# A change to a kernel

A Trainium2 kernel in Tile for eight cores. Each change is traced through the code before it is run; then its result is given, and at the end why.

## The inputs

From the reference program:

~~~python
D_MODEL = 1024
BATCH = 1
SEQ = 256
DEPTH = 2
N_EVEN = (DEPTH + 1) // 2
N_ODD = DEPTH // 2
HEAD_DIM = 64
N_HEADS = D_MODEL // HEAD_DIM
N_KV_HEADS = 4
GROUP = N_HEADS // N_KV_HEADS
Q_WIDTH = N_HEADS * HEAD_DIM
KV_WIDTH = N_KV_HEADS * HEAD_DIM
QKV_WIDTH = Q_WIDTH + 2 * KV_WIDTH
WINDOW = 128
BLOCK = 128
NEG_INF = -1e30
POOL_WINDOWS = (2, 4, 8, 16)
N_POOL_GROUPS = len(POOL_WINDOWS)
POOL_GROUP_DIM = D_MODEL // N_POOL_GROUPS
D_FF = 2816
N_EXPERTS = 8
TOP_K = 2
D_FF_EXPERT = 3584
RMS_EPS = 1e-5
kernel_name = "hybrid_swa_sink_alibi_pool_moe_trunk"
_drawn_inputs = setup_float32
def setup_float32(seed: int = 0) -> dict:
    key = jax.random.key(0)
    ks = jax.random.split(key, 24)
    f32 = jnp.float32
    nrm = lambda k, shape, scale: jax.random.normal(k, shape, f32) * scale
    gain = lambda k, shape: 1.0 + 0.05 * jax.random.normal(k, shape, f32)
    return {
        "x": jax.random.normal(ks[0], (BATCH, SEQ, D_MODEL), f32),
        "attn_norm": gain(ks[1], (N_EVEN, D_MODEL)),
        "attn_w_qkv": nrm(ks[2], (N_EVEN, D_MODEL, QKV_WIDTH), D_MODEL ** -0.5),
        "attn_sinks": nrm(ks[3], (N_EVEN, N_HEADS), 0.5),
        "attn_w_o": nrm(ks[4], (N_EVEN, Q_WIDTH, D_MODEL), Q_WIDTH ** -0.5),
        "ffn_norm": gain(ks[5], (N_EVEN, D_MODEL)),
        "ffn_w_gate": nrm(ks[6], (N_EVEN, D_MODEL, D_FF), D_MODEL ** -0.5),
        "ffn_w_up": nrm(ks[7], (N_EVEN, D_MODEL, D_FF), D_MODEL ** -0.5),
        "ffn_w_down": nrm(ks[8], (N_EVEN, D_FF, D_MODEL), D_FF ** -0.5),
        "pool_norm": gain(ks[9], (N_ODD, D_MODEL)),
        "pool_w": nrm(ks[10], (N_ODD, N_POOL_GROUPS, POOL_GROUP_DIM, POOL_GROUP_DIM), POOL_GROUP_DIM ** -0.5),
        "pool_scale": gain(ks[11], (N_ODD, D_MODEL)),
        "moe_norm": gain(ks[12], (N_ODD, D_MODEL)),
        "moe_w_router": nrm(ks[13], (N_ODD, D_MODEL, N_EXPERTS), D_MODEL ** -0.5),
        "moe_w_gate": nrm(ks[14], (N_ODD, N_EXPERTS, D_MODEL, D_FF_EXPERT), D_MODEL ** -0.5),
        "moe_w_up": nrm(ks[15], (N_ODD, N_EXPERTS, D_MODEL, D_FF_EXPERT), D_MODEL ** -0.5),
        "moe_w_down": nrm(ks[16], (N_ODD, N_EXPERTS, D_FF_EXPERT, D_MODEL), D_FF_EXPERT ** -0.5),
        "final_norm": gain(ks[17], (D_MODEL,)),
    }
def setup_float32(seed=0):
    import zlib
    import numpy as np
    out = dict(_drawn_inputs(seed))
    spreads = {}
    factors = {}
    for name, (base, spread) in spreads.items():
        noise = np.random.default_rng([zlib.crc32(name.encode()), seed]).standard_normal(out[name].shape)
        drawn = base * np.exp(spread * noise) if base else spread * noise
        out[name] = __import__('jax').numpy.asarray(drawn.astype(out[name].dtype))
    for name, factor in factors.items():
        out[name] = (out[name] * factor).astype(out[name].dtype)
    return out
def setup_inputs():
    return {k: jnp.asarray(v).astype(jnp.bfloat16) for k, v in setup_float32(0).items()}
~~~

## The kernel

This version passes the check below.

~~~python
import numpy as np
import ml_dtypes
from concourse import mybir
import concourse.bass as bass
A3 = ("core_a", "core_b", "hbm")
G8 = [list(range(8))]
BF = mybir.dt.bfloat16
F32 = mybir.dt.float32
I32 = mybir.dt.int32
AF = mybir.ActivationFunctionType
OP = mybir.AluOpType
AX = mybir.AxisListType
EPS = 1e-5
REG = ((0, 128), (130, 256))
SCW = 387
def input_shard_spec():
    return {
        "attn_sinks": (None, A3),
        "attn_w_o": (None, None, A3),
        "ffn_w_gate": (None, None, A3),
        "ffn_w_up": (None, None, A3),
        "ffn_w_down": (None, A3, None),
        "moe_w_gate": (None, A3, None, None),
        "moe_w_up": (None, A3, None, None),
        "moe_w_down": (None, A3, None, None),
    }
def _tables():
    q = np.arange(128)[:, None]
    dist = np.zeros((128, SCW), np.float32)
    for b, (c0, n) in enumerate(REG):
        d = b * 128 + q - np.arange(n)[None, :]
        dist[:, c0 : c0 + n] = np.where((d >= 0) & (d < 128), d, 1e33)
    slopes = np.exp2(-8.0 * np.arange(1, 17) / 16).astype(np.float32)
    core = np.zeros((8, 128, 4), np.float32)
    hi = slopes.astype(ml_dtypes.bfloat16).astype(np.float32)
    mix = np.zeros((8, 48, 4, 32), np.float32)
    for r in range(8):
        for hh in range(2):
            core[r, :, 2 * hh] = -hi[2 * r + hh]
            core[r, :, 2 * hh + 1] = hi[2 * r + hh] - slopes[2 * r + hh]
        for g, w in enumerate((2, 4, 8, 16)):
            for t in range(32):
                tok = 32 * r + t
                for j in range(min(w, tok + 1)):
                    mix[r, 16 + t - j, g, t] += 1.0 / min(tok + 1, w)
                mix[r, 16 + t, g, t] -= 1.0
    bf = np.zeros((128, 4, 128), np.float32)
    bf[:, 0, :] = np.eye(128)
    bf[:, 1, :] = np.triu(np.ones((128, 128)), 1)
    bf[:, 2:4, :] = np.arange(256).reshape(1, 2, 128)
    b16 = ml_dtypes.bfloat16
    return dist.astype(b16), core, bf.astype(b16), mix.reshape(8, 48, 128).astype(b16)
def kernel(tc, ins, outs):
    nc = tc.nc
    t_dist, t_core, t_bf, t_mix = _tables()
    d_dist = nc.inline_tensor(t_dist, name="t_dist")
    d_core = nc.inline_tensor(t_core, name="t_core")
    d_bf = nc.inline_tensor(t_bf, name="t_bf")
    d_mix = nc.inline_tensor(t_mix, name="t_mix")
    dve, act, pool, pe, sp_q = nc.vector, nc.scalar, nc.gpsimd, nc.tensor, nc.sync
    seq = []
    pin = tc.keep_in_program_order
    def exchange(dst, src, **kw):
        seq.append(0)
        with tc.collective(replica_groups=G8, shared_outs=[dst], sems=1, stream=f"e{len(seq)}") as cc:
            (r,) = cc.sems
            inc = cc.remote_dma_broadcast_einops(dst, src, remote_sem=r, **kw)
            cc.wait_inc(r, inc, acquire=[dst])
    def rsqrt(out, ms, pinned=True):
        n = out.shape[0]
        ln = act.activation(out=out, in_=ms, func=AF.Ln, bias=eps[0:n, :])
        if pinned:
            pin(ln)
        act.activation(out=out, in_=out, func=AF.Exp, scale=-0.5)
    with tc.sbuf_pool(name="keep", bufs=1) as kp, tc.psum_pool(name="ps", bufs=1) as pp:
        wg = kp.tile([128, 8, 3584], BF, name="wg")
        wu = kp.tile([128, 8, 3584], BF, name="wu")
        cbf = kp.tile([128, 4, 128], BF, name="cbf")
        gain = kp.tile([128, 40], F32, name="gain")
        onesm = kp.tile([128, 128], BF, name="onesm")
        ones1 = kp.tile([128, 128], BF, name="ones1")
        x3T = kp.tile([128, 8, 32], F32, name="x3T")
        eps = kp.tile([128, 1], F32, name="eps")
        ident = cbf[:, 0, :]
        G_FFN, G_POOL, G_MOE, G_FIN, G_SCALE = 0, 8, 16, 24, 32
        def ps(tag, shape, dt, name):
            return pp.tile(shape, dt, tag=tag, name=name)
        def warm(n, rhs):
            for _ in range(n):
                pin(pe.matmul(uqs[1][:, 1, :], lhsT=ones1[:], rhs=rhs, start=True, stop=True))
        def lnexp():
            pin(act.preload_act_table_set("natural_log_exp_and_others"))
        def silu():
            pin(act.preload_act_table_set("silu_and_others"))
        uqs = [ps("ch"[i], [128, 2, 256], F32, f"uq{i}") for i in range(2)]
        with tc.sbuf_pool(name="front", bufs=1) as fp:
            x_sb = fp.tile([128, 2, 1024], BF, name="x_sb", tag="T1")
            xv = ins["x"][0, :, :].rearrange("(t p) f -> p t f", p=128)
            for t in range(2):
                sp_q.dma_start(out=x_sb[:, t, :], in_=xv[:, t, :])
            act.dma_start(out=cbf[:, 0, :], in_=d_bf[:, 0, :])
            graw_a = fp.tile([8, 128], BF, name="graw_a")
            act.dma_start(out=graw_a[:], in_=ins["attn_norm"][0, :].rearrange("(k p) -> k p", p=128))
            wo = fp.tile([128, 8, 128], BF, name="wo")
            sp_q.dma_start(out=wo[:], in_=ins["attn_w_o"][0, :, :].rearrange("(p k) c -> p k c", p=128))
            pid = sp_q.partition_id()
            core = fp.tile([128, 4], F32, name="core")
            sp_q.dma_start(out=core[:], in_=d_core[bass.ds(pid, 1), :, :].rearrange("o p c -> (o p) c"))
            wqkv = fp.tile([128, 8, 320], BF, name="wqkv", tag="W6")
            wv_ = ins["attn_w_qkv"][0, :, :].rearrange("(k p) c -> p k c", p=128)
            sp_q.dma_start(out=wqkv[:, :, 0:128], in_=wv_[:, :, bass.ds(pid * 128, 128)])
            kcol = (pid // 2) * 64
            sp_q.dma_start(out=wqkv[:, :, 128:192], in_=wv_[:, :, bass.ds(kcol + 1024, 64)])
            sp_q.dma_start(out=wqkv[:, :, 256:320], in_=wv_[:, :, bass.ds(kcol + 1280, 64)])
            dist = fp.tile([128, SCW], BF, name="dist")
            pool.dma_start(out=dist[:], in_=d_dist[:, :])
            sink = fp.tile([128, 2], BF, name="sink")
            pool.dma_start(out=sink[:], in_=ins["attn_sinks"][0, :].partition_broadcast(128))
            g_raw = fp.tile([40, 128], BF, name="g_raw")
            for i, n in enumerate(["ffn_norm", "pool_norm", "moe_norm", "final_norm", "pool_scale"]):
                src = ins[n][:] if n == "final_norm" else ins[n][0, :]
                pool.dma_start(out=g_raw[8 * i : 8 * i + 8, :], in_=src.rearrange("(k p) -> k p", p=128))
            pid_pe = pe.partition_id()
            fg = fp.tile([128, 8, 352], BF, name="fg")
            fu = fp.tile([128, 8, 352], BF, name="fu")
            fd = fp.tile([128, 3, 1024], BF, name="fd")
            fuv = ins["ffn_w_up"][0, :, :].rearrange("(k p) c -> p k c", p=128)
            fgv = ins["ffn_w_gate"][0, :, :].rearrange("(k p) c -> p k c", p=128)
            for w, v_ in ((fu, fuv), (fg, fgv)):
                for k in range(0, 8, 4):
                    sp_q.dma_start(out=w[:, k : k + 4, :], in_=v_[:, k : k + 4, :])
            for c in range(2):
                sp_q.dma_start(out=fd[:, c, :], in_=ins["ffn_w_down"][0, c * 128 : (c + 1) * 128, :])
            sp_q.dma_start(out=fd[0:96, 2, :], in_=ins["ffn_w_down"][0, 256:352, :])
            mix = fp.tile([48, 4, 32], BF, name="mix")
            sp_q.dma_start(out=mix[:], in_=d_mix[bass.ds(pid, 1), :, :].rearrange("o p (g t) -> (o p) g t", g=4))
            wp = fp.tile([128, 4, 2, 256], BF, name="wp")
            pwv = ins["pool_w"][0, :, :, :].rearrange("g (c p) d -> p g c d", p=128)
            for g in range(0, 4, 2):
                sp_q.dma_start(out=wp[:, g : g + 2, :, :], in_=pwv[:, g : g + 2, :, :])
            wr = fp.tile([128, 8, 8], BF, name="wr")
            pool.dma_start(out=wr[:], in_=ins["moe_w_router"][0, :, :].rearrange("(k p) e -> p k e", p=128))
            pool.dma_start(out=cbf[:, 1:4, :], in_=d_bf[:, 1:4, :])
            mg = ins["moe_w_gate"][0, 0, :, :].rearrange("(k p) c -> p k c", p=128)
            mu = ins["moe_w_up"][0, 0, :, :].rearrange("(k p) c -> p k c", p=128)
            for j in range(7):
                for w, m_ in ((wg, mg), (wu, mu)):
                    for k in range(8):
                        sp_q.dma_start(out=w[:, k, j * 512 : (j + 1) * 512], in_=m_[:, k, j * 512 : (j + 1) * 512])
            wz = fp.tile([128, 256], BF, name="wz")
            dve.memset(ones1[:], 1.0)
            dve.memset(wz[:], 0.5)
            dve.memset(uqs[1][:], 0.0)
            warm(16, wz[:])
            dve.memset(eps[:], EPS)
            lnexp()
            dve.memset(onesm[:], 1.0 / 1024)
            dve.memset(uqs[0][:], 0.0)
            x1p_ = fp.tile([128, 8, 272], BF, name="x1p_")
            pool.memset(x1p_[:, :, 0:16], 0.0)
            snd = fp.tile([128, 2, 8, 4, 48], BF, name="snd")
            pool.memset(snd[:, :, 0, :, 0:16], 0.0)
            gpa = ps("g", [128, 8], BF, "gpa")
            pe.transpose(gpa[:], graw_a[:], cbf[0:8, 0, 0:8])
            gain_a = fp.tile([128, 8], F32, name="gain_a")
            dve.tensor_copy(out=gain_a[:], in_=gpa[:])
            diag = fp.tile([128, 4, 128], BF, name="diag")
            for i in range(4):
                dve.tensor_scalar(out=diag[:, i, :], in0=ident, scalar1=core[:, i : i + 1], scalar2=None, op0=OP.mult)
            ssq = fp.tile([128, 2], F32, name="ssq")
            rs = fp.tile([128, 2], F32, name="rs")
            junk = [fp.tile([128, 1024], BF, name=f"junk{t}") for t in range(2)]
            xn = fp.tile([128, 2, 1024], BF, name="xn", tag="T2")
            xnT = fp.tile([128, 8, 256], BF, name="xnT", tag="T3")
            act.activation(out=junk[0][:], in_=x_sb[:, 0, :], func=AF.Square, scale=1.0 / 32, accum_out=ssq[:, 0:1])
            dve.scalar_tensor_tensor(out=junk[1][:], in0=x_sb[:, 1, :], scalar=1.0 / 1024, in1=x_sb[:, 1, :], op0=OP.mult, op1=OP.mult, accum_out=ssq[:, 1:2])
            for t in range(2):
                rsqrt(rs[:, t : t + 1], ssq[:, t : t + 1], pinned=False)
                dve.tensor_scalar(out=xn[:, t, :], in0=x_sb[:, t, :], scalar1=rs[:, t : t + 1], scalar2=None, op0=OP.mult)
                xpa = ps("ab"[t], [128, 5, 128], BF, f"xpa{t}")
                xpb = ps("de"[t], [128, 3, 128], BF, f"xpb{t}")
                for k in range(8):
                    pe.transpose(xpa[:, k, :] if k < 5 else xpb[:, k - 5, :], xn[:, t, k * 128 : (k + 1) * 128], ident)
                warm(2 + t, wz[:])
                dve.tensor_tensor(out=xnT[:, 0:5, t * 128 : (t + 1) * 128], in0=xpa[:], in1=gain_a[:, 0:5].unsqueeze(2).to_broadcast([128, 5, 128]), op=OP.mult)
                for k in range(5, 8):
                    act.activation(out=xnT[:, k, t * 128 : (t + 1) * 128], in_=xpb[:, k - 5, :], func=AF.Copy, scale=gain_a[:, k : k + 1])
            dve.tensor_copy(out=wqkv[:, :, 192:256], in_=wqkv[:, :, 128:192])
            qp = ps("f", [128, 256], F32, "qp")
            kpp = ps("g", [128, 256], F32, "kpp")
            vp = ps("d", [128, 2, 64], F32, "vp")
            sps = [ps("ab"[hh], [128, SCW], F32, f"sp{hh}") for hh in range(2)]
            for hh in range(2):
                for i in range(2):
                    pe.matmul(sps[hh][:], lhsT=diag[:, 2 * hh + i, :], rhs=dist[:], start=(i == 0), stop=False)
                for c0, n in REG:
                    pe.matmul(sps[hh][:, c0 + n : c0 + n + 1], lhsT=ident, rhs=sink[:, hh : hh + 1], start=False, stop=False)
            for k in range(8):
                pe.matmul(qp[:], lhsT=wqkv[:, k, 0:128], rhs=xnT[:, k, :], start=(k == 0), stop=(k == 7))
            for k in range(8):
                pe.matmul(kpp[:], lhsT=wqkv[:, k, 128:256], rhs=xnT[:, k, :], start=(k == 0), stop=(k == 7))
            qT = fp.tile([128, 256], BF, name="qT")
            kT = fp.tile([128, 256], BF, name="kT")
            v = fp.tile([128, 2, 64], BF, name="v")
            act.activation(out=qT[:], in_=qp[:], func=AF.Copy, scale=0.125)
            dve.tensor_copy(out=kT[:], in_=kpp[:])
            for t in range(2):
                for k in range(8):
                    pe.matmul(vp[:, t, :], lhsT=xnT[:, k, t * 128 : (t + 1) * 128], rhs=wqkv[:, k, 256:320], start=(k == 0), stop=(k == 7))
            act.copy(out=v[:], in_=vp[:])
            m = fp.tile([128, 2, 2], F32, name="m")
            den = fp.tile([128, 2, 2], F32, name="den")
            oT = fp.tile([128, 256], BF, name="oT")
            for hh in range(2):
                lo = 64 * hh
                sp = sps[hh]
                p = fp.tile([128, SCW], BF, name=f"p{hh}")
                pb = fp.tile([128, 384], BF, name=f"pb{hh}")
                for b, (c0, n) in enumerate(REG):
                    pe.matmul(sp[:, c0 : c0 + n], lhsT=qT[lo : lo + 64, b * 128 : (b + 1) * 128], rhs=kT[lo : lo + 64, 0:n], start=False, stop=(b == 1))
                for b, (c0, n) in enumerate(REG):
                    dve.tensor_reduce(out=m[:, hh, b : b + 1], in_=sp[:, c0 : c0 + n + 1], axis=AX.X, op=OP.max, negate=True)
                    act.activation(out=p[:, c0 : c0 + n + 1], in_=sp[:, c0 : c0 + n + 1], func=AF.Exp, bias=m[:, hh, b : b + 1], accum_out=den[:, hh, b : b + 1])
                dve.reciprocal(out=den[:, hh, :], in_=den[:, hh, :])
                for b, (c0, n) in enumerate(REG):
                    dve.tensor_scalar(out=pb[:, 128 * b : 128 * b + n], in0=p[:, c0 : c0 + n], scalar1=den[:, hh, b : b + 1], scalar2=None, op0=OP.mult)
                ptp = ps("ed"[hh], [128, 3, 128], BF, f"ptp{hh}")
                for i in range(3):
                    pe.transpose(ptp[:, i, :], pb[:, i * 128 : (i + 1) * 128], ident)
                pT = fp.tile([128, 3, 128], BF, name=f"pT{hh}")
                dve.tensor_copy(out=pT[:], in_=ptp[:])
                op_ = ps("fg"[hh], [128, 256], F32, f"op{hh}")
                pe.matmul(op_[lo : lo + 64, 0:128], lhsT=v[:, 0, :], rhs=pT[:, 0, :], start=True, stop=True)
                pe.matmul(op_[lo : lo + 64, 128:256], lhsT=v[:, 0, :], rhs=pT[:, 1, :], start=True, stop=False)
                pe.matmul(op_[lo : lo + 64, 128:256], lhsT=v[:, 1, :], rhs=pT[:, 2, :], start=False, stop=True)
                act.copy(out=oT[lo : lo + 64, :], in_=op_[lo : lo + 64, :])
            oA = fp.tile([128, 8, 256], BF, name="oA", tag="T1b")
            exchange(oA[:], oT[:], repeat="R (a b) f -> S (R a) b f", sizes={"b": 8})
            xop = ps("d", [128, 2, 128], BF, "xop")
            for t in range(2):
                pe.transpose(xop[:, t, :], x_sb[:, t, bass.ds(pid_pe * 128, 128)], ident)
            xoT = fp.tile([128, 256], F32, name="xoT")
            act.copy(out=xoT[:], in_=xop[:].rearrange("p t c -> p (t c)"))
            gp = ps("e", [128, 40], BF, "gp")
            pe.transpose(gp[:], g_raw[:], cbf[0:40, 0, 0:40])
            dve.tensor_copy(out=gain[:], in_=gp[:])
            for w in (fu, fg):
                for k in range(8):
                    dve.tensor_scalar(out=w[:, k, :], in0=w[:, k, :], scalar1=gain[:, G_FFN + k : G_FFN + k + 1], scalar2=None, op0=OP.mult)
            warm(18, oT[:])
            x1p = ps("f", [128, 256], F32, "x1p")
            for r in range(8):
                pe.matmul(x1p[:], lhsT=wo[:, r, :], rhs=oA[:, r, :], start=(r == 0), stop=(r == 7))
            x1s = fp.tile([128, 256], BF, name="x1s")
            dve.tensor_tensor(out=x1s[:], in0=x1p[:], in1=xoT[:], op=OP.add)
            x1A = x1p_[:, :, 16:272]
            exchange(x1A, x1s[:], repeat="R p f -> S p R f")
            for g in range(4):
                for c in range(2):
                    pin(dve.tensor_scalar(out=wp[:, g, c, :], in0=wp[:, g, c, :], scalar1=gain[:, G_POOL + 2 * g + c : G_POOL + 2 * g + c + 1], scalar2=None, op0=OP.mult))
            wrf = fp.tile([128, 8, 8], F32, name="wrf")
            dve.tensor_tensor(out=wrf[:], in0=wr[:], in1=gain[:, G_MOE : G_MOE + 8].unsqueeze(2).to_broadcast([128, 8, 8]), op=OP.mult)
            warm(12, x1s[:])
            sq = fp.tile([128, 8, 256], BF, name="sq", tag="T3")
            act.activation(out=sq[:, 4:8, :], in_=x1A[:, 4:8, :], func=AF.Square)
            dve.tensor_tensor(out=sq[:, 0:4, :], in0=x1A[:, 0:4, :], in1=x1A[:, 0:4, :], op=OP.mult)
            MS = (128, 128, 96)
            gps = [ps(t_, [128, 256], F32, f"gp{i}")[:] for i, t_ in enumerate("bda")]
            ups = [uqs[0][:, 0, :], uqs[1][:, 0, :], ps("e", [128, 256], F32, "up2")[:]]
            msp = ps("g", [128, 256], F32, "msp")[:]
            rsb = fp.tile([128, 256], F32, name="rsb")
            aT = fp.tile([128, 3, 256], BF, name="aT")
            for c in range(3):
                M = MS[c]
                for w, o in ((fu, ups[c]), (fg, gps[c])):
                    for k in range(8):
                        pe.matmul(o[:M, :], lhsT=w[:, k, c * 128 : c * 128 + M], rhs=x1A[:, k, :], start=(k == 0), stop=(k == 7))
                    if c == 0 and w is fu:
                        for k in range(8):
                            pe.matmul(msp, lhsT=onesm[:], rhs=sq[:, k, :], start=(k == 0), stop=(k == 7))
                        rsqrt(rsb[:], msp)
                gs = fp.tile([128, 256], F32, name=f"gs{c}", tag=f"gs{c%2}")
                us = fp.tile([128, 256], F32, name=f"us{c}", tag=f"us{c%2}")
                dve.tensor_tensor(out=us[:M], in0=ups[c][:M], in1=rsb[:M], op=OP.mult)
                dve.tensor_tensor(out=gs[:M], in0=gps[c][:M], in1=rsb[:M], op=OP.mult)
                act.activation(out=gs[:M], in_=gs[:M], func=AF.Silu)
                dve.tensor_tensor(out=aT[:M, c, :], in0=gs[:M], in1=us[:M], op=OP.mult)
            rcv = fp.tile([128, 2, 8, 192], BF, name="rcv", tag="W6")
            dpt = {t_: ps(t_, [128, 256], F32, f"dp{t_}")[:] for t_ in "fgbdea"}
            dps = [dpt["f"], dpt["g"], uqs[0][:, 0, :], dpt["b"], uqs[1][:, 0, :], dpt["d"], dpt["e"], dpt["a"]]
            for k in range(8):
                dp = dps[k]
                for c in range(3):
                    pe.matmul(dp, lhsT=fd[: MS[c], c, k * 128 : (k + 1) * 128], rhs=aT[: MS[c], c, :], start=(c == 0), stop=(c == 2))
                h, kh = k // 4, k % 4
                src = dp.rearrange("p (s t) -> p s t", s=8)
                (dve.tensor_copy if k % 2 == 0 else act.copy)(out=snd[:, h, :, kh, 16:48], in_=src)
                if k % 2 == 1:
                    dve.tensor_copy(out=snd[:, h, 1:8, kh - 1 : kh + 1, 0:16], in_=snd[:, h, 0:7, kh - 1 : kh + 1, 32:48])
                if kh == 3:
                    exchange(rcv[:, h, :, :], snd[:, h, :, :, :].rearrange("p s k t -> p s (k t)"), rearrange="R p S f -> S p R f")
            lnexp()
            x2b = fp.tile([128, 8, 48], BF, name="x2b")
            sq2 = fp.tile([128, 8, 48], BF, name="sq2")
            x2o = fp.tile([128, 8, 32], F32, name="x2o")
            zb = fp.tile([48, 4, 256], BF, name="zb")
            mixs = fp.tile([48, 4, 32], BF, name="mixs")
            warm(14, aT[:, 1, :])
            ms2 = uqs[0][0:48, 1, 0:1]
            for h in range(2):
                x2p = ps("bd"[h], [128, 4, 48], F32, f"x2p{h}")
                if h == 1:
                    warm(3, aT[:, 1, :])
                pin(pe.matmul(x2p[:], lhsT=ident, rhs=x1p_[:, 4 * h : 4 * h + 4, bass.ds(pid_pe * 32, 48)], start=True, stop=False))
                for r in range(8):
                    pin(pe.matmul(x2p[:].rearrange("p k t -> p (k t)"), lhsT=ident, rhs=rcv[:, h, r, :], start=False, stop=(r == 7)))
                dve.tensor_copy(out=x2b[:, 4 * h : 4 * h + 4, :], in_=x2p[:])
                act.activation(out=sq2[:, 4 * h : 4 * h + 4, :], in_=x2b[:, 4 * h : 4 * h + 4, :], func=AF.Square)
                dve.tensor_copy(out=x2o[:, 4 * h : 4 * h + 4, :], in_=x2p[:, :, 16:48])
                for gg in range(2):
                    g = 2 * h + gg
                    z = ps("efga"[g], [48, 256], F32, f"z{g}")
                    for c in range(2):
                        pe.matmul(z[:], lhsT=x2b[:, 2 * g + c, :], rhs=wp[:, g, c, :], start=(c == 0), stop=(c == 1))
                    (dve.tensor_copy if gg == 0 else act.copy)(out=zb[:, g, :], in_=z[:])
                    if g == 2:
                        for k in range(8):
                            pin(pe.matmul(ms2, lhsT=sq2[:, k, :], rhs=onesm[:, 0:1], start=(k == 0), stop=(k == 7)))
            warm(3, aT[:, 1, :])
            rs2 = fp.tile([48, 1], F32, name="rs2")
            rsqrt(rs2[:], ms2)
            dve.tensor_scalar(out=mixs[:], in0=mix[:], scalar1=rs2[:], scalar2=None, op0=OP.mult)
            yp = ps("e", [128, 8, 32], F32, "yp")
            x3g = fp.tile([128, 8, 32], BF, name="x3g")
            sq3 = fp.tile([128, 8, 32], BF, name="sq3")
            for k in range(8):
                pe.matmul(yp[:, k, :], lhsT=zb[:, k // 2, (k % 2) * 128 : (k % 2) * 128 + 128], rhs=mixs[:, k // 2, :], start=True, stop=True)
            warm(6, aT[:, 1, :])
            dve.tensor_tensor(out=x3T[:], in0=yp[:], in1=gain[:, G_SCALE : G_SCALE + 8].unsqueeze(2).to_broadcast([128, 8, 32]), op=OP.mult)
            dve.tensor_tensor(out=x3T[:], in0=x3T[:], in1=x2o[:], op=OP.add)
            act.activation(out=sq3[:], in_=x3T[:], func=AF.Square)
            dve.tensor_tensor(out=x3g[:], in0=x3T[:], in1=gain[:, G_MOE : G_MOE + 8].unsqueeze(2).to_broadcast([128, 8, 32]), op=OP.mult)
            ms3 = ps("b", [32, 1], F32, "ms3")
            for k in range(8):
                pin(pe.matmul(ms3[:], lhsT=sq3[:, k, :], rhs=onesm[:, 0:1], start=(k == 0), stop=(k == 7)))
            rs3 = fp.tile([32, 1], F32, name="rs3")
            rsqrt(rs3[:], ms3[:])
            lgp = ps("g", [32, 8], F32, "lgp")
            for k in range(8):
                pin(pe.matmul(lgp[:], lhsT=x3T[:, k, :], rhs=wrf[:, k, :], start=(k == 0), stop=(k == 7)))
            lg = fp.tile([32, 8], F32, name="lg")
            m8 = fp.tile([32, 8], F32, name="m8")
            ex = fp.tile([32, 8], F32, name="ex")
            dsum = fp.tile([32, 1], F32, name="dsum")
            gates = fp.tile([32, 8, 2], F32, name="gates")
            pin(dve.tensor_scalar(out=lg[:], in0=lgp[:], scalar1=rs3[:], scalar2=None, op0=OP.mult))
            pin(dve.tensor_copy(out=gates[:, :, 1], in_=rs3[:].to_broadcast([32, 8])))
            pin(dve.max(out=m8[:], in_=lg[:]))
            pin(dve.tensor_scalar(out=ex[:], in0=lg[:], scalar1=m8[:, 0:1], scalar2=None, op0=OP.subtract))
            pin(act.activation(out=ex[:], in_=ex[:], func=AF.Exp))
            snd2 = fp.tile([32, 1024], BF, name="snd2", tag="T1")
            tps = [ps("f", [32, 5, 128], BF, "tp0"), ps("a", [32, 3, 128], BF, "tp1")]
            for i, (k0, n) in enumerate(((0, 5), (5, 3))):
                for k in range(n):
                    pin(pe.transpose(tps[i][:, k, :], x3g[:, k0 + k, :], ident))
            pin(dve.tensor_copy(out=snd2[:, 0:640], in_=tps[0][:].rearrange("p k f -> p (k f)")))
            pin(act.copy(out=snd2[:, 640:1024], in_=tps[1][:].rearrange("p k f -> p (k f)")))
            warm(16, aT[:, 1, :])
            pin(dve.scalar_tensor_tensor(out=ex[:], in0=lg[:], scalar=m8[:, 1:2], in1=ex[:], op0=OP.is_ge, op1=OP.mult, accum_out=dsum[:]))
            dve.reciprocal(out=dsum[:], in_=dsum[:])
            dve.tensor_scalar(out=gates[:, :, 0], in0=ex[:], scalar1=dsum[:], scalar2=None, op0=OP.mult)
            hA = kp.tile([128, 2, 1024], BF, name="hA")
            cer = kp.tile([128, 2, 2], F32, name="cer")
            exchange(hA[:], snd2[:], repeat="R (b p) f -> S (R p) b f", sizes={"b": 2})
            exchange(cer[:], gates[:], rearrange="R (b p) S a -> S (R p) b a", sizes={"b": 2})
            ce = cer[:, :, 0]
            silu()
        with tc.sbuf_pool(name="late", bufs=1, reuse_waits="tile") as lp:
            wdt = [lp.tile([128, 8 if i < 3 else 4, 1024], BF, name=f"wd{i}", tag=f"wd{i}") for i in range(4)]
            md = ins["moe_w_down"][0, 0, :, :].rearrange("(k p) c -> p k c", p=128)
            for h in range(4):
                for f in range(0, 28, 2):
                    nc.sync.dma_start(out=wdt[f // 8][:, f % 8 : f % 8 + 2, h * 256 : (h + 1) * 256], in_=md[:, f : f + 2, h * 256 : (h + 1) * 256])
            iota = cbf[:, 2:4, :].rearrange("p a c -> p (a c)")
            mask = lp.tile([128, 2], F32, name="mask")
            maskb = lp.tile([128, 2], BF, name="maskb")
            nc.vector.tensor_scalar(out=maskb[:], in0=ce, scalar1=0.0, scalar2=None, op0=OP.is_gt)
            nc.vector.scalar_tensor_tensor(out=mask[:], in0=ce, scalar=0.0, in1=cer[:, :, 1], op0=OP.is_gt, op1=OP.mult)
            pos = ps("a", [128, 3], F32, "pos")
            nc.tensor.matmul(pos[:, 2:3], lhsT=ones1[:], rhs=maskb[:, 0:1], start=True, stop=False)
            nc.tensor.matmul(pos[:, 2:3], lhsT=ones1[:], rhs=maskb[:, 1:2], start=False, stop=True)
            nc.tensor.matmul(pos[:, 0:1], lhsT=cbf[:, 1, :], rhs=maskb[:, 0:1], start=True, stop=True)
            nc.tensor.matmul(pos[:, 1:2], lhsT=cbf[:, 1, :], rhs=maskb[:, 1:2], start=True, stop=False)
            nc.tensor.matmul(pos[:, 1:2], lhsT=ones1[:], rhs=maskb[:, 0:1], start=False, stop=True)
            warm(6, cbf[:, 2:4, :].rearrange("p a c -> p (a c)"))
            cnt = lp.tile([128, 2], I32, name="cnt")
            nc.vector.tensor_scalar(out=cnt[:, 0:1], in0=pos[:, 2:3], scalar1=1.0, scalar2=None, op0=OP.max)
            poss = lp.tile([128, 3], F32, name="poss")
            nc.vector.tensor_copy(out=poss[:], in_=pos[:])
            S = lp.tile([128, 2, 256], BF, name="S")
            SW = lp.tile([128, 2, 256], BF, name="SW")
            for b in range(2):
                nc.vector.tensor_scalar(out=S[:, b, :], in0=iota, scalar1=poss[:, b : b + 1], scalar2=mask[:, b : b + 1], op0=OP.is_equal, op1=OP.mult)
            nE = nc.values_load(cnt[0:1, 0:1], engines=[nc.tensor.engine, nc.scalar.engine, nc.vector.engine], min_val=1, max_val=256)
            pr, pr2 = nc.tensor.shape_register(0), nc.tensor.shape_register(1)
            ar, vr = nc.scalar.shape_register(0), nc.vector.shape_register(0)
            nc.tensor.move_shape([pr], [[(1, nE)]])
            nc.tensor.move_shape([pr2], [[(1, ((nE + 127) // 256) * 255 + 1)]])
            nc.scalar.move_shape([ar], [[(1, nE), (256, 2)]])
            nc.vector.move_shape([vr], [[(1, nE), (256, 2)]])
            def mm(o, lhsT, rhs, reg, **kw):
                nc.tensor.matmul(o.shape_from_register(reg), lhsT=lhsT, rhs=rhs.shape_from_register(reg), **kw)
            hT = lp.tile([128, 8, 256], BF, name="hT")
            for i in range(4):
                hp = ps("defg"[i], [128, 2, 256], F32, f"hp{i}")
                for j in range(2):
                    k = 2 * i + j
                    for b in range(2):
                        mm(hp[:, j, :], hA[:, b, k * 128 : (k + 1) * 128], S[:, b, :], pr, start=(b == 0), stop=(b == 1))
                if i % 2 == 0:
                    nc.vector.tensor_copy(out=hT[:, 2 * i : 2 * i + 2, :].shape_from_register(vr), in_=hp[:].shape_from_register(vr))
                else:
                    nc.scalar.activation(out=hT[:, 2 * i : 2 * i + 2, :].shape_from_register(ar), in_=hp[:].shape_from_register(ar), func=AF.Copy)
            for b in range(2):
                nc.vector.tensor_scalar(out=SW[:, b, :], in0=iota, scalar1=poss[:, b : b + 1], scalar2=cer[:, b, 0:1], op0=OP.is_equal, op1=OP.mult)
            aE = lp.tile([128, 28, 256], BF, name="aE")
            St = lp.tile([128, 2, 8, 2, 16], BF, name="St")
            gqs = [ps("ab"[i], [128, 2, 256], F32, f"gq{i}") for i in range(2)]
            sils = [lp.tile([128, 2, 256], F32, name=f"sil{i}") for i in range(2)]
            for i in range(2):
                nc.gpsimd.memset(sils[i][:], 0.0)
            for j in range(14):
                gq, uq, sil = gqs[j % 2], uqs[j % 2], sils[j % 2]
                for w, o in ((wg, gq), (wu, uq)):
                    for i in range(2):
                        f = 2 * j + i
                        for k in range(8):
                            mm(o[:, i, :], w[:, k, f * 128 : (f + 1) * 128], hT[:, k, :], pr, start=(k == 0), stop=(k == 7))
                nc.scalar.activation(out=sil[:].shape_from_register(ar), in_=gq[:].shape_from_register(ar), func=AF.Silu)
                nc.vector.tensor_tensor(out=aE[:, 2 * j : 2 * j + 2, :], in0=sil[:], in1=uq[:], op=OP.mult)
                if j == 1:
                    stp = ps("d", [128, 2, 2, 128], BF, "stp")
                    for h in range(2):
                        for b in range(2):
                            pe.transpose(stp[:, h, b, :], SW[:, b, h * 128 : (h + 1) * 128], ident)
                    for h in range(2):
                        act.copy(out=St[:, h, :, :, :].rearrange("p s b t -> p b s t"), in_=stp[:, h, :, :].rearrange("p b (s t) -> p b s t", s=8))
            yT = wg[:, :, 0:256]
            ys = [wg[:, :, 512:640], wu[:, :, 1024:1152]]
            pool.memset(yT, 0.0)
            vr2 = dve.shape_register(1)
            dve.move_shape([vr2], [[(1, nE)]])
            cut = ((0, 6), (6, 8))
            snd3 = [wu[:, :, 256 * h : 256 * h + 32 * (b - a)] for h, (a, b) in enumerate(cut)]
            rcv3 = [wu[:, :, 512 + 256 * h : 512 + 256 * h + 32 * (b - a)] for h, (a, b) in enumerate(cut)]
            lnexp()
            def turn(q):
                for h in range(2):
                    tpp = ps("dg"[h], [128, 2, 128], BF, f"tpp{q}_{h}")
                    for j in range(2):
                        pe.transpose(tpp[:, j, :], yT[:, 2 * q + j, h * 128 : (h + 1) * 128], ident)
                    (dve.tensor_copy if h == 0 else act.copy)(out=ys[h][:, 2 * q : 2 * q + 2, :], in_=tpp[:])
            def scatter(q):
                for j in range(2):
                    k = 2 * q + j
                    zp = uqs[j][:, 0, :]
                    pe.matmul(zp, lhsT=ys[0][:, k, :], rhs=St[:, 0, :, :, :].rearrange("p s b t -> p (s b t)"), start=True, stop=False)
                    mm(zp, ys[1][:, k, :], St[:, 1, :, :, :].rearrange("p s b t -> p (s b t)"), pr2, start=False, stop=True)
                for j in range(2):
                    k = 2 * q + j
                    h = 0 if k < 6 else 1
                    kl = k - cut[h][0]
                    dst = snd3[h][:, :, kl * 32 : (kl + 1) * 32]
                    src = uqs[j][:, 0, :].rearrange("p (s t) -> p s t", s=8)
                    (dve.tensor_copy if j == 0 else act.copy)(out=dst, in_=src)
            def wd(f, c0, n):
                return wdt[f // 8][:, f % 8, c0 : c0 + n]
            for q in range(3):
                yps = [ps(("ab", "ef")[q % 2][j], [128, 256], F32, f"yt{q}_{j}") for j in range(2)]
                for f in range(28):
                    for j in range(2):
                        k = 2 * q + j
                        mm(yps[j][:], wd(f, k * 128, 128), aE[:, f, :], pr, start=(f == 0), stop=(f == 27))
                    if f == 4 and q > 0:
                        turn(q - 1)
                    if f == 12 and q > 0:
                        scatter(q - 1)
                for j in range(2):
                    dve.tensor_copy(out=yT[:, 2 * q + j, :].shape_from_register(vr2), in_=yps[j][:].shape_from_register(vr2))
            yq = [ps("ef"[h], [128, 256], F32, f"yq{h}") for h in range(2)]
            dve.memset(yq[1][:], 0.0)
            for f in range(28):
                pe.matmul(yq[0][:], lhsT=aE[:, f, 0:128], rhs=wd(f, 768, 256), start=(f == 0), stop=(f == 27))
                mm(yq[1][:], aE[:, f, 128:256], wd(f, 768, 256), pr2, start=(f == 0), stop=(f == 27))
                if f == 8:
                    turn(2)
                if f == 15:
                    scatter(2)
            exchange(rcv3[0], snd3[0], rearrange="R p S f -> S p R f")
            dve.tensor_copy(out=ys[0][:, 6:8, :], in_=yq[0][:].rearrange("p (k c) -> p k c", k=2))
            act.copy(out=ys[1][:, 6:8, :], in_=yq[1][:].rearrange("p (k c) -> p k c", k=2))
            scatter(3)
            exchange(rcv3[1], snd3[1], rearrange="R p S f -> S p R f")
            identf = lp.tile([128, 128], F32, name="identf")
            dve.tensor_copy(out=identf[:], in_=ident)
            sq4 = lp.tile([128, 8, 32], BF, name="sq4")
            x4g = lp.tile([128, 8, 32], BF, name="x4g")
            otp = [ps("dg"[i], [32, 4, 128], BF, f"otp{i}") for i in range(2)]
            flat = "p k t -> p (k t)"
            a, b = cut[0]
            x4p0 = ps("b", [128, b - a, 32], F32, "x4p0")
            x4 = lp.tile([128, 6, 32], F32, name="x4")
            for r in range(8):
                mmi = pe.matmul(x4p0[:].rearrange(flat), lhsT=ident, rhs=rcv3[0][:, r, :], start=(r == 0), stop=(r == 7))
                if r == 0:
                    pin(mmi)
            dve.tensor_tensor(out=x4[:], in0=x4p0[:], in1=x3T[:, a:b, :], op=OP.add)
            act.activation(out=sq4[:, a:b, :], in_=x4[:], func=AF.Square)
            dve.tensor_tensor(out=x4g[:, a:b, :], in0=x4[:], in1=gain[:, G_FIN + a : G_FIN + b].unsqueeze(2).to_broadcast([128, b - a, 32]), op=OP.mult)
            a, b = cut[1]
            x4p1 = [ps(t_, [128, b - a, 32], F32, f"x4p1{t_}") for t_ in "ef"]
            for o in x4p1:
                pin(pe.matmul(o[:].rearrange(flat), lhsT=identf[:], rhs=x3T[:, a:b, :].rearrange(flat), start=True, stop=False))
            for k in range(6):
                pe.transpose(otp[k // 4][:, k % 4, :], x4g[:, k, :], ident)
            warm(4, St[:, 0, :, :, :].rearrange("p s b t -> p (s b t)"))
            for o in x4p1:
                for r in range(8):
                    pe.matmul(o[:].rearrange(flat), lhsT=ident, rhs=rcv3[1][:, r, :], start=False, stop=(r == 7))
            act.activation(out=sq4[:, a:b, :], in_=x4p1[0][:], func=AF.Square)
            dve.tensor_tensor(out=x4g[:, a:b, :], in0=x4p1[1][:], in1=gain[:, G_FIN + a : G_FIN + b].unsqueeze(2).to_broadcast([128, b - a, 32]), op=OP.mult)
            for k in range(a, b):
                pe.transpose(otp[k // 4][:, k % 4, :], x4g[:, k, :], ident)
            ms4 = uqs[0][0:32, 1, 0:1]
            for k in range(8):
                pe.matmul(ms4, lhsT=sq4[:, k, :], rhs=onesm[:, 0:1], start=(k == 0), stop=(k == 7))
            rs4 = lp.tile([32, 1], F32, name="rs4")
            rsqrt(rs4[:], ms4)
            os_ = [lp.tile([32, 512], BF, name=f"os{h}") for h in range(2)]
            oF = [wg[0:32, :, 1024 + 512 * h : 1536 + 512 * h] for h in range(2)]
            dve.tensor_scalar(out=os_[0][:], in0=otp[0][:].rearrange("p k f -> p (k f)"), scalar1=rs4[:], scalar2=None, op0=OP.mult)
            act.activation(out=os_[1][:], in_=otp[1][:].rearrange("p k f -> p (k f)"), func=AF.Copy, scale=rs4[:])
            ov = outs[0][0, :, :].rearrange("(r p) f -> p r f", p=32)
            for h in range(2):
                exchange(oF[h], os_[h][:], repeat="R p f -> S p R f")
                (sp_q if h == 0 else act).dma_start(out=ov[:, :, 512 * h : 512 * h + 512], in_=oF[h])
~~~

## The check

Each version is built for the chip and then run in the instruction-level simulator with its race detector on. The run must end, and the outputs must be finite and agree with the reference within bounds. A version can fail by a data race, a semaphore race, a deadlock, NaN or inf, wrong values, a read of memory that it has not written, or a refusal by the build. The simulator fills memory that was never written with NaN and refuses most reads of bytes that still belong to an earlier tile. Tile gives a tile its slot at its first write; tiles of one tag take their slots in the order in which the code first writes them, while other ready work may be reordered; a deadlock over slots is found when the kernel is built. The race detector takes semaphore waits and drains, with what follows from them, as order. Queue order serves between TensorE's matmuls and transposes, except in the row-tile case below; on another engine it does not order a compute instruction's write after an earlier compute instruction's read, whatever the distance. It also counts as data races, when nothing orders them, two engines on one PSUM bank and 32-partition quadrant, reads included; two matmuls from different row tiles of one tiling mode into one bank and quadrant; and two Pool instructions in which different Q7 cores both read or both write the same 16 partitions, the cores being counted from each operand's start partition. A wait on an engine's compute instruction covers its earlier compute instructions. Most reads of SBUF or PSUM bytes last written under another tensor's name are refused, padding included.

## Change 1, to the kernel above

~~~diff
--- before.py
+++ after.py
@@ -103,6 +103,10 @@
             act.dma_start(out=graw_a[:], in_=ins["attn_norm"][0, :].rearrange("(k p) -> k p", p=128))
             wo = fp.tile([128, 8, 128], BF, name="wo")
             sp_q.dma_start(out=wo[:], in_=ins["attn_w_o"][0, :, :].rearrange("(p k) c -> p k c", p=128))
+            fg = fp.tile([128, 8, 352], BF, name="fg")
+            fu = fp.tile([128, 8, 352], BF, name="fu")
+            fuv = ins["ffn_w_up"][0, :, :].rearrange("(k p) c -> p k c", p=128)
+            sp_q.dma_start(out=fu[:, 0:2, :], in_=fuv[:, 0:2, :])
             pid = sp_q.partition_id()
             core = fp.tile([128, 4], F32, name="core")
             sp_q.dma_start(out=core[:], in_=d_core[bass.ds(pid, 1), :, :].rearrange("o p c -> (o p) c"))
@@ -121,14 +125,11 @@
                 src = ins[n][:] if n == "final_norm" else ins[n][0, :]
                 pool.dma_start(out=g_raw[8 * i : 8 * i + 8, :], in_=src.rearrange("(k p) -> k p", p=128))
             pid_pe = pe.partition_id()
-            fg = fp.tile([128, 8, 352], BF, name="fg")
-            fu = fp.tile([128, 8, 352], BF, name="fu")
             fd = fp.tile([128, 3, 1024], BF, name="fd")
-            fuv = ins["ffn_w_up"][0, :, :].rearrange("(k p) c -> p k c", p=128)
             fgv = ins["ffn_w_gate"][0, :, :].rearrange("(k p) c -> p k c", p=128)
-            for w, v_ in ((fu, fuv), (fg, fgv)):
-                for k in range(0, 8, 4):
-                    sp_q.dma_start(out=w[:, k : k + 4, :], in_=v_[:, k : k + 4, :])
+            for w, v_, ks in ((fu, fuv, (2, 5, 8)), (fg, fgv, (0, 4, 8))):
+                for k, k1 in zip(ks, ks[1:]):
+                    sp_q.dma_start(out=w[:, k:k1, :], in_=v_[:, k:k1, :])
             for c in range(2):
                 sp_q.dma_start(out=fd[:, c, :], in_=ins["ffn_w_down"][0, c * 128 : (c + 1) * 128, :])
             sp_q.dma_start(out=fd[0:96, 2, :], in_=ins["ffn_w_down"][0, 256:352, :])
@@ -481,6 +482,8 @@
                     for j in range(2):
                         k = 2 * q + j
                         mm(yps[j][:], wd(f, k * 128, 128), aE[:, f, :], pr, start=(f == 0), stop=(f == 27))
+                    if q == 2 and f >= 14 and f % 2:
+                        warm(1, cbf[:, 2:4, :].rearrange("p a c -> p (a c)"))
                     if f == 4 and q > 0:
                         turn(q - 1)
                     if f == 12 and q > 0:
@@ -492,9 +495,9 @@
             for f in range(28):
                 pe.matmul(yq[0][:], lhsT=aE[:, f, 0:128], rhs=wd(f, 768, 256), start=(f == 0), stop=(f == 27))
                 mm(yq[1][:], aE[:, f, 128:256], wd(f, 768, 256), pr2, start=(f == 0), stop=(f == 27))
-                if f == 8:
+                if f == 6:
                     turn(2)
-                if f == 15:
+                if f == 12:
                     scatter(2)
             exchange(rcv3[0], snd3[0], rearrange="R p S f -> S p R f")
             dve.tensor_copy(out=ys[0][:, 6:8, :], in_=yq[0][:].rearrange("p (k c) -> p k c", k=2))
@@ -523,7 +526,7 @@
                 pin(pe.matmul(o[:].rearrange(flat), lhsT=identf[:], rhs=x3T[:, a:b, :].rearrange(flat), start=True, stop=False))
             for k in range(6):
                 pe.transpose(otp[k // 4][:, k % 4, :], x4g[:, k, :], ident)
-            warm(4, St[:, 0, :, :, :].rearrange("p s b t -> p (s b t)"))
+            warm(6, St[:, 0, :, :, :].rearrange("p s b t -> p (s b t)"))
             for o in x4p1:
                 for r in range(8):
                     pe.matmul(o[:].rearrange(flat), lhsT=ident, rhs=rcv3[1][:, r, :], start=False, stop=(r == 7))
~~~

### Trace

1. The hunks, in the diff's order.
 - Hunk 1: the `tile()` calls for `fg` and `fu`, and the view `fuv`, move up before `pid`. A new SP load fills `fu[:, 0:2, :]`.
 - Hunk 2: the old declarations go. The `fu` load becomes two pieces from `ks = (2, 5, 8)`; `fg` uses `(0, 4, 8)`.
 - Hunk 3: in the `q` loop, at `q == 2` and odd `f >= 14`, one `warm(1, ...)` is added. It writes `uqs[1][:, 1, :]` (tag "h") and reads `ones1` and `cbf[:, 2:4, :]`.
 - Hunk 4: `turn(2)` moves from f = 8 to f = 6, and `scatter(2)` from f = 15 to f = 12. They touch tags d and g, `uqs`, `ys` and `snd3`.
 - Hunk 5: `warm(4)` becomes `warm(6)` on `uqs[1][:, 1, :]`.

2. Does every row block of `fu` and `fg` still arrive?
 - For `fu`, the early load covers k = 0, 1. `zip((2,5,8), (5,8))` gives 2:5 and 5:8, so k = 2..4 and 5..7. The union is 0..7 with no overlap.
 - For `fg`, the pairs are 0:4 and 4:8.
 - Source and destination slices use the same indices, and `fuv` is defined before its first use. `fgv` is defined before the loop, as is `fu`. The loop variables `k` and `k1` are not read later without being set again.

3. Is the new load legal, and is its reader ordered after it?
 - It is a bf16 to bf16 copy from SP with no cast. The partition dimension of 128 comes first, and the runs are 352 elements. Descriptors number 256 in all, or about 16 per engine, far below the limit.
 - The first reader is `dve.tensor_scalar(out=w[:, k, :], in0=w[:, k, :], ...)`. For k = 0, 1 it depends on the early DMA, for k = 2..4 on the second and for k = 5..7 on the third.
 - DMAs of one queue do not complete in issue order, per the Trainium skill's page on DMA. The reader can therefore not rest on issue order alone. Tile draws a dependency from each writing access of the tile, so nothing rests on queue order.

4. Can the earlier first write of `fu` change space or block a slot?
 - Tile gives the slot at the first write. `fu` has its own tag in a pool with `bufs=1`, and no earlier tile uses that tag. It waits for nothing.
 - The tags and sizes in `front` are unchanged, so the sum is unchanged. Addresses inside `front` may shift.
 - `late` then reuses those bytes under `reuse_waits="tile"`, which names the wait on the former tiles. Do late tiles depend on what lay there?
 - `sils` are memset in full. `hT` is written in nE columns and read through `pr` in nE columns. `S`, `SW`, `St` and `aE` are written in full before use, `aE` from whole `sil` and whole `uq`. No late read relies on old contents at a particular address.

5. Operands of the new `warm`.
 - `rhs` is `cbf[:, 2:4, :]` flattened to [128, 256], loaded by `pool.dma_start(out=cbf[:, 1:4, :], ...)` and already read by `iota`. `lhsT` is `ones1`, memset at the start.
 - The output is 256 fp32 columns, 1 KiB inside the 2 KiB bank of tag h. The operands are legal, and `cbf` stays alive in `kp`.

6. How often does it run, and into which neighbours?
 - Trips q = 0 and q = 1: none. At q = 2, f = 0..13: none. Then it runs at f = 15, 17, 19, 21, 23, 25 and 27, so seven times.
 - At q = 2 the open groups are `yps` in tags "a" and "b", since `("ab","ef")[0]` is "ab". The warm has `start=True`, which clears bits in the whole bank it writes. That is bank h, not a or b. The open `yps` sums keep their bits.

7. Can the clear hit a group open in bank h itself?
 - At q = 2, f = 12, `scatter(1)` runs. For j = 1, `zp = uqs[1][:, 0, :]` gets one matmul with `start=True` over 256 columns, then `mm(..., pr2, start=False, stop=True)`. Both are traced before f = 15.
 - If the scheduler moved a warm between them, on a chip the second matmul would overwrite instead of adding, giving finite wrong values. What holds the order?
 - Both write the same tile in the same bank. Tile tracks bank-level overlap inside a tensor and gives two TensorE instructions queue order. The scatter pair precedes the `warm` in the code. TensorE runs matmuls in program order, so the pair completes before the clear.

8. Does the warm collide with the reader of bank h?
 - For j = 1, `act.copy` reads `uqs[1][:, 0, :]` after the pair. The warm at f = 15 writes another half of the same bank, which is a conflict between two engines if unordered. The bytes are disjoint, so byte tracking alone would miss it.
 - The bank tracker for one tensor serializes the two engines, so the warm waits for the ScalarE copy.
 - Could that wait close a cycle? The copy needs the two zp matmuls and free `snd3` bytes in `wu`. The last readers of that `wu` range are the gate/up matmuls, all earlier on the queue. It also follows `turn(1)`'s copy on ScalarE, which needs transposes at f = 4. Nothing there waits on a matmul from f = 15 on.

9. Who reads the half that the warm fills?
 - After the `j` loop of 14, `uqs[1]` is read only as `[:, 0, :]` in `scatter`. `ms4` uses `uqs[0]`. The VectorE read of all of `uq` in the 14-step loop is earlier. The values stay unread.

10. After the warms, `scatter(2)` at yq trip f = 12 writes `uqs[1][:, 0, :]` with `start=True` again. It covers all 256 columns, so bits and data start fresh.

11. `turn(2)` at f = 6.
 - It reads `yT[:, 4:6, ...]`, written by `dve.tensor_copy(... yps[j] ...)` after q = 2 ends. That copy waits only for f = 27 of q = 2, which lies ahead on the queue.
 - The slots for `tpp2_0` and `tpp2_1` follow `tpp1_*`, whose readers ran in q = 2. `otp` comes later, so the order within tags d and g is the same.
 - The open `yq` groups are in e and f, which transposes in d and g do not clear.

12. `scatter(2)` at f = 12.
 - It needs `ys[0]` and `ys[1]` blocks 4 and 5 from `turn(2)` at f = 6, still earlier in the code. k = 4, 5 fall in h = 0, before `exchange(rcv3[0], ...)`, which remains after the loop.
 - With `pr2` at 1 or 256 columns, the second matmul touches part or all of what the first wrote in full.

13. `warm(6)` reads `St[:, 0]`, 8·2·16 = 256 columns, written at j = 1. Before it, `scatter(3)`'s copy reads bank h; the same tracked bank dependency as in step 8 holds for two more writes.

14. Weighing. No fault was met. The riskiest new access is the warm at q = 2, f = 15 into bank h beside `scatter(1)`. It is closed by its output `uqs[1][:, 1, :]` being part of the same tile that `zp = uqs[j][:, 0, :]` names, so bank tracking and program order both apply. The forecast is that the version passes.

Verdict before the run: it passes the check (chance of passing: 92 in 100).

### Result

The version passed the check.

## Why change 1 passed

A near version read memory that it had not written, or went out of bounds:

~~~text
concourse.bass_interp.WorkerFailure: Worker process crashed during simulation: 1 (exit code 1), 2 (exit code 1), 3 (exit code 1), 4 (exit code 1), 5 (exit code 1), 6 (exit code 1), 7 (exit code 1), 8 (exit code 1)
Worker 1 raised RuntimeError: Attempt to read data for sbuf tensor hT_985 (id: 92) accessed memory that's potentially conflicting with
- qT_386 (line 203, id: 39)
- sq_541 (line 265, id: 55)
(The other workers' errors are in this exception's `raised`, and on stderr.)
~~~

From that version to this one:

~~~diff
--- before.py
+++ after.py
@@ -484,5 +484,5 @@
                         mm(yps[j][:], wd(f, k * 128, 128), aE[:, f, :], pr, start=(f == 0), stop=(f == 27))
                     if q == 2 and f >= 14 and f % 2:
-                        warm(1, hT[:, 0, :])
+                        warm(1, cbf[:, 2:4, :].rearrange("p a c -> p (a c)"))
                     if f == 4 and q > 0:
                         turn(q - 1)
~~~

The weak spot is the moving operand of the added `warm(1, ...)` at `q == 2`. `warm` has no shape register, so its matmul streams all 256 columns it is given. It passes `cbf[:, 2:4, :].rearrange("p a c -> p (a c)")`, and `pool.dma_start(out=cbf[:, 1:4, :], in_=d_bf[:, 1:4, :])` writes every one of those columns under the name `cbf`, in pool `kp`, which outlives `front`.

The near version passed `hT[:, 0, :]`. `hT` is written only through `vr` and `ar`, both `[(1, nE), (256, 2)]`, so a row holds `nE` new columns, and the bytes past them still belong to older tiles. The message says so: a read of `hT_985` conflicts with `qT_386` and `sq_541`, both tiles of `front`, whose space `late` reuses. It names no reading instruction, but the two versions differ only in the operand of the added `warm`, and with that operand replaced the refusal is gone, so the read is that `warm`'s. The existing readers of `hT` use `mm`, which trims `rhs` to `nE` through `pr`, so they stay inside the written part.

The deciding rule comes from the check: most reads of bytes last written under another tensor's name are refused.

The warm's output goes to `uqs[1][:, 1, :]`, the tile `scatter` uses. Its `start=True` clears bits of bank h only, while the open `yps` sums lie in a and b.

On a chip. No chip run of this version is shown, and a pass in the simulator leaves that open.

The trace in hindsight. The forecast was right. Step 5 decided it: the operand is `cbf[:, 2:4, :]`, loaded whole by its own DMA. Step 4 had already recorded that `hT` is "written in nE columns and read through `pr` in nE columns", the fact on which the near version failed.

Seven warms (f = 15 to 27, odd), 1 KiB of output, 256 columns of `St[:, 0]`, and 1 or 256 columns for `pr2` all recount.

Step 7 rests on queue order between TensorE instructions, and steps 8 and 13 on Tile ordering two engines on one tile's bank; the pass bears these out for this build in the simulator, including the absence of a cycle over slots. Step 14 ranked the PSUM output as riskiest, though the near version failed on the input.

To carry over. When a filler matmul is added to a kernel with run-time sizes, check that its full-width operand was written in every column under its own name, and not only in the `nE` columns that a shape register covered.
